# A change to a kernel

A Trainium2 kernel in Tile. Each change is traced through the code before it is run; then its result is given, and at the end why.

## The inputs

From the reference program:

~~~python
D_MODEL = 1024
BATCH = 1
SEQ = 256
DEPTH = 1
D_MIX = D_MODEL
HG_HEADS = 4
HG_DK = 128
HG_DV = 128
HG_WIDTH = HG_HEADS * HG_DV
HG_CHUNK = 64
SA_HEADS = 4
SA_HEAD_DIM = 64
SA_WIDTH = SA_HEADS * SA_HEAD_DIM
IDX_HEADS = 8
IDX_DIM = 32
IDX_TOPK_MAX = 256
IDX_TOPK_DIV = 4
Q_BLOCK = 128
CV_WIDTH = D_MIX - HG_WIDTH - SA_WIDTH
CV_WIDTH_FILTER = 31
D_FF = 4 * D_MODEL
N_MOD = 6
EPS = 1e-6
NEG_BIG = -1e30
TINY = 1e-30
IN_SIZES = (
    HG_HEADS * HG_DK,
    HG_HEADS * HG_DK,
    HG_WIDTH,
    HG_WIDTH,
    SA_WIDTH,
    SA_WIDTH,
    SA_WIDTH,
    IDX_HEADS * IDX_DIM,
    IDX_DIM,
    IDX_HEADS,
    2 * CV_WIDTH,
)
D_IN = sum(IN_SIZES)
DEPTH_2 = 2
CHUNK = 64
P_DIM = 256
MLA_HEADS = 8
MLA_NOPE = 64
MLA_ROPE = 32
MLA_V = 64
Q_LORA = 256
KV_LORA = 256
ROPE_BASE = 10000.0
SB_HEADS = 8
SB_DIM = 64
FOX_HEADS = 16
FOX_DIM = 64
D_FF_2 = ((-(-8 * D_MODEL // 3)) + 255) // 256 * 256
DEEPNORM_ALPHA = (2.0 * DEPTH_2) ** 0.25
N_EVEN = (DEPTH_2 + 1) // 2
def setup_inputs(seed=0):
    out = dict(first_inputs(seed))
    for name, value in second_inputs(seed + 1).items():
        if name != "x":
            out[name + "_2"] = value
    return out
def setup_inputs(seed=0):
    import zlib
    import numpy as np
    out = dict(_drawn_inputs(seed))
    spreads = {}
    factors = {'norm_mix_w': 5.028,
     'norm_mlp_w': 2.863,
     'hg_onorm_w': 8.0,
     'cv_b': 8.0,
     'cv_ln_w': 8.0,
     'cv_ln_b': 25.983,
     'a_q_norm_2': 8.0,
     'a_kv_norm_2': 8.0,
     'ple_b_gate_2': 8.0}
    for name, (base, spread) in spreads.items():
        noise = np.random.default_rng([zlib.crc32(name.encode()), seed]).standard_normal(out[name].shape)
        drawn = base * np.exp(spread * noise) if base else spread * noise
        out[name] = __import__('jax').numpy.asarray(drawn.astype(out[name].dtype))
    for name, factor in factors.items():
        out[name] = (out[name] * factor).astype(out[name].dtype)
    return out
~~~

## The kernel

This version passes the check below. Parts that the changes do not touch are left out, as marked.

~~~python
import math
from contextlib import ExitStack, contextmanager, nullcontext
from itertools import zip_longest
import numpy as np
import concourse.bass as bass
import concourse.tile as tile
from concourse import mybir
from concourse.masks import make_identity
F32 = mybir.dt.float32
F32R = mybir.dt.float32r
U8 = mybir.dt.uint8
AF = mybir.ActivationFunctionType
ALU = mybir.AluOpType
AX = mybir.AxisListType
PSUM = bass.MemoryType.PSUM
P = 128
T = 256
D = 1024
KT = 8
NEG = -1e30
TINY = 1e-30
ALPHA = 4.0 ** 0.25
N_MASK = 7
# ... lines 24 to 36 left out
class Net:
    def __init__(self, ctx, tc, a, out):
        self.ctx, self.tc, self.nc, self.a, self.out = ctx, tc, tc.nc, a, out
        self.const = ctx.enter_context(tc.tile_pool(name="const", bufs=1))
        self.wp = ctx.enter_context(tc.tile_pool(name="wp", bufs=1))
        self.xp = ctx.enter_context(tc.tile_pool(name="xp", bufs=1))
        self.sm = ctx.enter_context(tc.tile_pool(name="sm", bufs=4))
# ... lines 44 to 49 left out
        self.sides, self.active = [], []
        self.ends, self.extra_until, self.turn = {}, 0, 0
    def nm(self, s):
        self.uid += 1
        return f"{s}_{self.uid}"
    def ps(self, ring="ps"):
        ring = self.rings.get(ring, ring)
        return self.pp.tile([P, 512], F32, tag=ring, name=self.nm(ring), bufs=self.ring_bufs)
    def psum(self, bufs, rings={}):
        self.rings = rings
        return self.tc.tile_pool(name=self.nm("psum"), bufs=bufs, space=PSUM, reuse_waits="tile")
    def side_ps(self):
        return self.ps(self.side_ring)
    def small(self, shape, tag, bufs=4, dt=F32):
        return self.sm.tile(shape, dt, tag=tag, name=self.nm(tag), bufs=bufs)
    SPLITS, RAWS, PARTS, RAWS0, EXTRA = 5, 7, 7, 8, 3
    def mat(self, name, lead):
        m = self.a[name][lead]
        return m[0] if len(m.shape) == 3 else m
    def piece(self, name, lead, r0, r1, c0, c1, split=True):
        self.plan.append((name, lead, r0, r1, c0, c1, split))
    def _load(self, i):
        name, lead, r0, r1, c0, c1, _ = self.plan[i]
        nk, n = (r1 - r0) // P, c1 - c0
        if i < self.start_pieces and name == "ada_w":
            r = self.phase.tile([P, 1024], F32, tag="raw0", name=self.nm("raw0"), bufs=self.RAWS0)[:, :nk * n]
        else:
            r = self.wp.tile([P, 1024], F32, tag="raw", name=self.nm("raw"), bufs=self.RAWS)[:, :nk * n]
        self.nc.sync.dma_start(out=r.rearrange("p (k c) -> p k c", k=nk),
                               in_=self.mat(name, lead)[r0:r1, c0:c1].rearrange("(k p) c -> p k c", p=P))
        self.raws[i] = r
    def _split(self, i):
# ... lines 82 to 93 left out
        pool, sfx, bufs = self.wp, "", self.PARTS
# ... lines 95 to 98 left out
        hi = pool.tile([P, 1024], F32R, tag="whi" + sfx, name=self.nm("whi"), bufs=bufs)[:, :nk * n]
        lo = pool.tile([P, 1024], F32R, tag="wlo" + sfx, name=self.nm("wlo"), bufs=bufs)[:, :nk * n]
        self.split(hi, lo, r)
        self.ready[i] = cols(hi), cols(lo)
    def weight(self, *key):
        i = self.used
        assert self.plan[i][:6] == key, (self.plan[i], key)
        self.used += 1
        self.prefetch(i + 1 + self.ahead)
        return self.ready.pop(i)
    def prefetch(self, n):
        while True:
            if self.splitted < min(self.loaded, n):
                self._split(self.splitted)
                self.splitted += 1
            elif self.loaded < min(len(self.plan), max(self.splitted + self.RAWS, min(self.splitted + self.RAWS + self.RAWS0, self.start_pieces))):
                self._load(self.loaded)
                self.loaded += 1
            else:
                break
    def up_keys(self, name, lead, c0, n=256):
        if n <= P:
            return [(name, lead, 0, D, c0, c0 + n)]
        return [(name, lead, r, r + 512, c0, c0 + n) for r in (0, 512)]
    def down_keys(self, name, lead, r0, n=256, c=D):
        return [(name, lead, r, r + P, 0, c) for r in range(r0, r0 + n, P)]
    def plan_all(self, keys, split=True):
        for k in keys:
            self.piece(*k, split)
    def fetch(self, keys):
        parts = [self.weight(*k) for k in keys]
        return sum((p[0] for p in parts), []), sum((p[1] for p in parts), [])
    def up_w(self, *a, **k):
        return self.fetch(self.up_keys(*a, **k))
    def down_w(self, *a, **k):
        return self.fetch(self.down_keys(*a, **k))
    def split(self, hi, lo, src):
        self.last_hi = self.nc.scalar.copy(hi, src).ins
        self.nc.vector.tensor_tensor(lo, src, hi.bitcast(F32), op=ALU.subtract)
    @staticmethod
    def blocks(x, ks=range(KT)):
        return [x[0][:, k, :] for k in ks], [x[1][:, k, :] for k in ks]
    def ws(self, out, w, cols, x):
        wh, wl = w
        xh, xl = x
        mm = self.nc.tensor.matmul
        n = len(wh)
        for k in range(n):
            mm(out, wh[k][:, cols], xh[k], start=k == 0, stop=False)
            mm(out, wh[k][:, cols], xl[k], start=False, stop=False)
        for k in range(n):
            mm(out, wl[k][:, cols], xh[k], start=False, stop=k == n - 1)
    def as_(self, outs, x, ti, w, colss, st=True, sp=True):
        wh, wl = w
        xh, xl = x
        t = self.tsl(ti)
        mm = self.nc.tensor.matmul
# ... lines 156 to 163 left out
        return last.ins
    def rstd(self, out, var, eps, scale=1.0):
        nc = self.nc
        t = self.small([P, 1], "rs_t")
        nc.vector.tensor_scalar(t, var, scale, eps, op0=ALU.mult, op1=ALU.add)
        return nc.gpsimd.tensor_tensor(out, t, self.half, op=ALU.pow).ins
    def transpose_half(self, src, h, ring):
        p = self.ps(ring)
        for j in range(4):
            k = 4 * h + j
            self.nc.tensor.transpose(p[:, j * P:(j + 1) * P], src[:, k * P:(k + 1) * P], self.ident)
        return p.rearrange("p (k t) -> p k t", k=4)
    def tsl(self, ti):
        return slice(ti * P, (ti + 1) * P)
    def new_x(self):
        xh = self.xp.tile([P, KT, T], F32R, tag="xh", name=self.nm("xh"), bufs=2)
        xl = self.xp.tile([P, KT, T], F32R, tag="xl", name=self.nm("xl"), bufs=2)
        return xh, xl
    def square_sum(self, y):
        ss = self.small([P, 1], "n_ss")
        junk = self.big("xn", [P, D], bufs=2)
        self.nc.scalar.activation(out=junk, in_=y, func=AF.Square, accum_out=ss)
        return ss
    HALVES = (slice(0, 512), slice(512, D))
    def to_feature(self, src, ti, x, h, ring="ac"):
        ts, ks = self.tsl(ti), slice(4 * h, 4 * h + 4)
        p = self.transpose_half(src, h, ring)
        self.split(x[0][:, ks, ts], x[1][:, ks, ts], p)
# ... lines 192 to 244 left out
    def final_norm_tile(self, ti, x, g):
        rs = self.gated_residual(ti, 1)
        y = self.xtok[ti]
        for h in range(2):
            s = self.HALVES[h]
            self.nc.vector.scalar_tensor_tensor(y[:, s], y[:, s], rs, g[:, s], op0=ALU.mult, op1=ALU.mult)
            self.to_feature(y, ti, x, h)
    def load_vectors(self):
        nc, a = self.nc, self.a
        c = self.const
        self.ident = c.tile([P, P], F32, name="ident")
        make_identity(nc, self.ident)
        self.half = c.tile([P, 1], F32, name="half")
        nc.vector.memset(self.half, -0.5)
        self.ones = c.tile([P, P], F32, name="ones")
        nc.vector.memset(self.ones, 1.0)
        self.eps6 = c.tile([P, 1], F32, name="eps6")
        nc.vector.memset(self.eps6, 1e-6)
        self.sel = c.tile([P, P], F32, name="sel")
# ... lines 264 to 272 left out
    def group(self, items, name, queue):
        nc = self.nc
        rows = self.phase.tile([P, P], F32, tag="vrows", name=self.nm("vrows"), bufs=2)
# ... lines 276 to 283 left out
        def finish():
            p = self.ps()
            last = nc.tensor.transpose(p[:, :r], rows[:r, :], self.ident[:r, :r])
            t = self.const.tile([P, r], F32, name=name)
            nc.vector.tensor_copy(t, p[:, :r])
            for key, n in items:
                self.v[key] = t[:, pos[key]:pos[key] + n]
            return last.ins
        return finish
    def more_vectors(self):
# ... lines 294 to 296 left out
        cw = self.phase.tile([P, 256], F32, name="cvrows")
# ... lines 298 to 301 left out
        self.rope = c.tile([P, 2, 2, 16], F32, name="rope")
        nc.gpsimd.dma_start(out=self.rope.rearrange("p a b c -> p (a b c)"), in_=a["rope"])
        m32 = self.phase.tile([P, N_MASK * 64], mybir.dt.int32, name="m32")
        nc.gpsimd.dma_start(out=m32, in_=a["masks"])
        self.bf = c.tile([16, 1], F32, name="bf")
# ... lines 307 to 315 left out
        w4 = self.phase.tile([P, 64, 1], F32, name="cvw4")
        nc.vector.tensor_copy(w4.rearrange("p a b -> p (a b)"), p[:, :64])
        eye = self.phase.tile([P, 1, 32], F32, name="eye")
# ... lines 319 to 321 left out
        self.cvs = self.xp.tile([P, 64, 32], F32, tag="rows", name="cvs", bufs=1)
        nc.gpsimd.tensor_tensor(self.cvs, eye.to_broadcast([P, 64, 32]), w4.to_broadcast([P, 64, 32]), op=ALU.mult)
        self.mask = c.tile([P, N_MASK, 64], U8, name="masks")
        with self.tc.issue_after(self.last_f):
            nc.vector.tensor_copy(self.mask.rearrange("p a b -> p (a b)"), m32)
        self.mlamask = c.tile([P, 3 * P], F32, name="mlamask")
        nc.gpsimd.memset(self.mlamask, 0.0)
        self.carry = c.tile([P, 3 * P], F32, name="carry")
        nc.gpsimd.memset(self.carry, 1.0)
        for ti in range(2):
# ... lines 332 to 337 left out
        self.rep = c.tile([32, P], F32, name="rep")
# ... lines 339 to 342 left out
    def advance(self, n=1):
        for _ in range(n):
            while len(self.active) < self.depth and self.sides:
                self.active.append(self.sides.pop(0))
            if not self.active:
                return
            g = self.active.pop(0)
            try:
                next(g)
                self.active.append(g)
            except StopIteration:
                pass
    @staticmethod
    def together(*gens):
        for _ in zip_longest(*gens):
            pass
    def drain(self, left=0):
        while len(self.active) + len(self.sides) > left:
            self.advance()
            if not left:
                self.prefetch(min(self.splitted + 1, self.used + self.PARTS))
    def weave(self, main, steps, depth=2):
        self.depth = depth
        for _ in main:
            self.advance(steps)
    def up_units(self, w, x, p):
        for i in range(2):
            self.ws(p[:, i, :], w, slice(i * P, (i + 1) * P), x)
            if i == 0:
                yield
    def tok_units(self, w, x, p, n=256):
        for ti in range(2):
            self.as_([p[:, ti, :]], x, ti, w, [slice(0, n)])
            if ti == 0:
                yield
    def bank(self, n=256, ring="ps"):
        return self.ps(ring)[:, :2 * n].rearrange("p (c t) -> p c t", c=2)
    def big(self, tag, shape, dt=F32, bufs=1):
        return self.phase.tile(shape, dt, tag=tag, name=self.nm(tag), bufs=bufs)
    def ada(self):
        nc, c = self.nc, self.const
        cs = self.small([P, 8], "cs", bufs=1)
        nc.scalar.activation(out=cs, in_=self.v["c"], func=AF.Sigmoid)
        ca = self.small([P, 8], "ca", bufs=1)
        nc.vector.tensor_mul(ca, cs, self.v["c"])
        self.cb = c.tile([P, 8, 32], F32, name="cb")
        nc.vector.tensor_copy(self.cb, ca.unsqueeze(2).to_broadcast([P, 8, 32]))
        self.modc = c.tile([P, 4, 8], F32, name="modc")
    def plan_ada(self, m, q):
        self.plan_all(self.up_keys("ada_w", 0, m * D + q * 256), False)
# ... lines 393 to 415 left out
    def gate_bias(self, m):
        self.nc.scalar.dma_start(out=self.grow[:, m // 3, :],
                                 in_=self.a["ada_b"][0][m * D:(m + 1) * D].partition_broadcast(P))
    def load_tokens(self):
        self.xtok = []
        for ti in range(2):
            t = self.xp.tile([P, D], F32, tag="xtok", name=self.nm("xtok"), bufs=2)
            self.nc.scalar.dma_start(out=t, in_=self.a["x"][0][self.tsl(ti), :])
            self.xtok.append(t)
    def first_norm(self):
        nc = self.nc
        self.xt1 = self.big("xt", [P, KT, T])
        for ti in range(2):
            y = self.xtok[ti]
            rs = self.small([P, 1], "n_rs")
            self.norm_pow = self.rstd(rs, self.square_sum(y), 1e-6, 1.0 / D)
            xn = self.big("xn", [P, D], bufs=2)
            nc.vector.tensor_scalar(xn, y, rs, None, op0=ALU.mult)
            for h in range(2):
                nc.scalar.copy(self.xt1[:, 4 * h:4 * h + 4, self.tsl(ti)], self.transpose_half(xn, h, "ac"))
    def modulate(self, x, q):
        nc = self.nc
        xh, xl = x
        for k in (2 * q, 2 * q + 1):
            f = self.big("xf", [P, T], bufs=3)
            self.last_f = nc.vector.tensor_scalar(f, self.xt1[:, k, :], self.modc[:, 1, k:k + 1],
                                                  self.modc[:, 0, k:k + 1], op0=ALU.mult, op1=ALU.add).ins
            self.split(xh[:, k, :], xl[:, k, :], f)
    WARM = 12
    FIRST = [(2816, 296), (512, 512), (0, 512)]
    def plan_start(self):
        for m in (1, 0):
            self.plan_ada(m, 0)
        for q in range(4):
            for i, (c0, n) in enumerate(self.FIRST):
                if i < 2 and q < 3:
                    self.plan_ada(1 - i, q + 1)
                self.piece("w_in", 0, 256 * q, 256 * q + 256, c0, c0 + n)
        self.start_pieces = len(self.plan)
    def start(self):
        nc = self.nc
        z = self.zero
        banks = [[self.pp.tile([P, 512], F32, tag=f"first{i}_{j}", name=f"first{i}_{j}", bufs=1)
# ... lines 459 to 496 left out
    HP = 32 + T
# ... lines 498 to 500 left out
    ADAS = [(m, q) for m in (3, 4, 2, 5) for q in range(4)]
    def plan_mix1(self):
        ada = list(self.ADAS)
        for (kind, g, c0), n in zip(self.MIX1, self.ADA1):
            self.plan_all(self.up_keys("w_in", 0, c0))
            for _ in range(n):
                self.plan_ada(*ada.pop(0))
        assert not ada
    def lower_bound(self):
# ... lines 510 to 518 left out
        self.lb = self.const.tile([P, 4], F32, name="lb")
        nc.vector.tensor_tensor(self.lb, lbe, lbe, op=ALU.subtract)
        self.lb1 = self.const.tile([P, 4], F32, name="lb1m")
        nc.vector.tensor_scalar(self.lb1, self.lb, -1.0, 1.0, op0=ALU.mult, op1=ALU.add)
    def mix1_tiles(self):
        big = self.big
        t = self.t1 = type("Tiles", (), {})()
        t.mh, t.ml = self.new_x()
# ... lines 527 to 529 left out
        t.hp = big("hp", [P, 2, self.HP])
# ... lines 531 to 540 left out
        pair = lambda p: p.rearrange("p (c t) -> p c t", c=2)
# ... lines 542 to 558 left out
    def index_keys(self):
        nc, t = self.nc, self.t1
        p = self.ps("ac")
        nc.tensor.matmul(p[:, :T], self.rep, t.ikw[:32, :], start=True, stop=True)
        for ti in range(2):
            nc.tensor.transpose(p[:, T + ti * 40:T + ti * 40 + 40], t.ikw[:, self.tsl(ti)], self.ident[:40, :40])
        nc.scalar.copy(t.ik, p[:, :T])
        nc.vector.tensor_scalar(t.iw, p[:, T:T + 80].rearrange("p (a b) -> p a b", a=2)[:, :, 32:40], 8.0 ** -0.5,
                                None, op0=ALU.mult)
    def mix1(self, x):
        nc, big, t = self.nc, self.big, self.t1
# ... lines 570 to 599 left out
    def wait_for(self, *keys):
        while not all(k in self.got for k in keys):
            yield
    def convolve(self):
        nc, hp = self.nc, self.t1.hp
# ... lines 605 to 622 left out
        self.grow = self.xp.tile([P, 2, D], F32, tag="rows", name="grow", bufs=1)
# ... lines 624 to 627 left out
        nc, big = self.nc, self.big
        mh, ml, acc = self.t1.mh, self.t1.ml, self.cacc
# ... lines 630 to 650 left out
    def hgrn(self, g):
        nc, big, t = self.nc, self.big, self.t1
        f, kk, q, qp, vt, hg, mh, ml = t.hf, t.hk, t.hq, t.hqp, t.vt, t.hg, t.mh, t.ml
        hs = slice(2 * g, 2 * g + 2)
        at = big(f"hat{g}", [P, 4, 64])
        nc.gpsimd.memset(at, 0.0)
        def level(lv, kt, qt):
            p = self.side_ps()
            for h in range(2):
                for c in range(4):
                    ts = slice(64 * c, 64 * c + 64)
                    o = 64 * (c % 2)
                    r = 64 * (2 * h + c // 2)
                    nc.tensor.matmul(p[o:o + 64, r:r + 64], kt[:, 2 * g + h, ts], qt[:, 2 * g + h, ts],
                                     start=True, stop=True)
            nc.vector.copy_predicated(at, self.mask[:, lv:lv + 1, :].to_broadcast([P, 4, 64]),
                                      p[:, :256].rearrange("p (g i) -> p g i", g=4))
        level(0, kk, q)
# ... lines 669 to 672 left out
        for lv in range(6):
# ... lines 674 to 679 left out
            k4 = kv.rearrange("p (n two b) -> p n two b", two=2, b=b)
            nc.vector.tensor_tensor(q4[:, :, 1, :], q4[:, :, 1, :], tv[:, :, 0:1].to_broadcast([P, n, b]), op=ALU.mult)
            nc.vector.tensor_tensor(k4[:, :, 0, :], k4[:, :, 0, :], tv[:, :, 1:2].to_broadcast([P, n, b]), op=ALU.mult)
            nt = big(f"htot{g}_{lv % 2}", [P, 256 >> (lv % 2)])[:, :n]
            nc.vector.tensor_tensor(nt, tv[:, :, 0], tv[:, :, 1], op=ALU.mult)
            tot = nt
        t64 = tot.rearrange("p (h c) -> p h c", h=2)
        atf = f[:, hs, :].rearrange("p h (t i) -> p h t i", t=2)
        nc.gpsimd.memset(atf[64:128, :, :, 0:64], 0.0)
        at4 = at.rearrange("p (h t) i -> p h t i", h=2)
        nc.scalar.copy(atf[0:64, :, :, 0:64], at4[0:64])
        nc.scalar.copy(atf[64:128, :, :, 64:128], at4[64:128])
        p = self.side_ps()
        for h in range(2):
            for ti in range(2):
                r = 64 * (2 * h + ti)
                nc.tensor.matmul(p[0:64, r:r + 64], kk[:, 2 * g + h, P * ti:P * ti + 64],
                                 qp[:, 2 * g + h, P * ti + 64:P * ti + 128], start=True, stop=True)
        nc.scalar.copy(atf[0:64, :, :, 64:128], p[0:64, :256].rearrange("p (h t i) -> p h t i", h=2, t=2))
        yield
        nc.vector.tensor_tensor(qp[:, hs, 192:256], qp[:, hs, 192:256], t64[:, :, 2:3].to_broadcast([P, 2, 64]), op=ALU.mult)
        nc.vector.tensor_tensor(kk[:, hs, 0:64], kk[:, hs, 0:64], t64[:, :, 1:2].to_broadcast([P, 2, 64]), op=ALU.mult)
        for h in range(2):
            nc.tensor.matmul(p[:, 256 + P * h:256 + P * (h + 1)], kk[:, 2 * g + h, 0:P], qp[:, 2 * g + h, P:T],
                             start=True, stop=True)
        al = at.rearrange("p (h two) i -> p h (two i)", two=2)
        nc.scalar.copy(al, p[:, 256:].rearrange("p (h i) -> p h i", h=2))
        yield from self.wait_for(("hi", g), ("hg", g))
        o = q[:, hs, :]
        pv = self.bank(256, self.side_ring)
        for j in range(2):
            h = 2 * g + j
            vs = slice(P * h, P * (h + 1))
            nc.tensor.matmul(pv[:, j, 0:P], vt[:, 0, vs], atf[:, j, 0, :], start=True, stop=True)
            nc.tensor.matmul(pv[:, j, P:T], vt[:, 1, vs], atf[:, j, 1, :], start=True, stop=False)
            nc.tensor.matmul(pv[:, j, P:T], vt[:, 0, vs], al[:, j, :], start=False, stop=True)
        nc.scalar.copy(o, pv)
        rs = qp[:, hs, :]
        nc.scalar.activation(out=rs, in_=pv, func=AF.Square)
        yield
        p = self.side_ps()
        nc.tensor.matmul(p, self.ones, rs.rearrange("p h t -> p (h t)"), start=True, stop=True)
        r2 = kk[:, hs, :]
        nc.scalar.activation(out=r2, in_=p.rearrange("p (h t) -> p h t", h=2), func=AF.Ln, scale=1.0 / P, bias=self.eps6)
        nc.scalar.activation(out=r2, in_=r2, func=AF.Exp, scale=-0.5)
        for j in range(2):
            h = 2 * g + j
            nc.vector.scalar_tensor_tensor(o[:, j, :], o[:, j, :], self.v["hg_onorm_w"][:, h:h + 1], r2[:, j, :],
                                           op0=ALU.mult, op1=ALU.mult)
        nc.vector.tensor_mul(o, o, hg[:, hs, :])
        self.split(mh[:, hs, :], ml[:, hs, :], o)
    def dsa(self):
        nc, big, t = self.nc, self.big, self.t1
        iq, ik, iw, sq, sk, sv, mh, ml = t.iq, t.ik, t.iw, t.sq, t.sk, t.sv, t.mh, t.ml
        mask = big("dmask", [P, 3 * P])
        cols = (slice(0, P), slice(P, 3 * P))
        for ti in range(2):
            n = P * (ti + 1)
            sc = mask[:, cols[ti]]
            for h in range(8):
                r = 32 * (h % 4)
                p = self.side_ps()
                nc.tensor.matmul(p[:, :n], iq[r:r + 32, h // 4, self.tsl(ti)], ik[r:r + 32, :n], start=True, stop=True)
                rl = big("irl", [P, 256], bufs=2)
                nc.scalar.activation(out=rl[:, :n], in_=p[:, :n], func=AF.Relu, scale=32.0 ** -0.5)
                if h == 0:
                    nc.vector.tensor_scalar(sc, rl[:, :n], iw[:, ti, h:h + 1], None, op0=ALU.mult)
                else:
                    nc.vector.scalar_tensor_tensor(sc, rl[:, :n], iw[:, ti, h:h + 1], sc, op0=ALU.mult, op1=ALU.add)
                if h % 2:
                    yield
            nc.gpsimd.affine_select(out=sc, in_=sc, pattern=[[-1, n]], compare_op=ALU.is_ge, fill=NEG,
                                    base=ti * P, channel_multiplier=1)
            for r in range(8):
                m8 = self.small([P, 8], "m8", bufs=2)
                nc.vector.max(out=m8, in_=sc)
                nc.vector.match_replace(out=sc, in_to_replace=m8, in_values=sc, imm_value=-3e38)
                if r % 2:
                    yield
            nc.vector.tensor_scalar(sc, sc, -2e38, NEG, op0=ALU.is_gt, op1=ALU.mult)
            nc.gpsimd.affine_select(out=sc, in_=sc, pattern=[[-1, n]], compare_op=ALU.is_ge, fill=NEG,
                                    base=ti * P, channel_multiplier=1)
        yield from self.wait_for(("sv", 0))
        def logits(lg, p, j):
            nc.vector.scalar_tensor_tensor(lg, p, 0.125, mask, op0=ALU.mult, op1=ALU.add)
        for hp in range(2):
            yield from self.pair(lambda j: (sq[64 * j:64 * j + 64, hp, :], sk[64 * j:64 * j + 64, hp, :]), logits,
                                 lambda j, s: sv[:, s, 64 * (2 * hp + j):64 * (2 * hp + j) + 64], mh, ml, 4 + hp)
    COLS = (slice(0, P), slice(P, 3 * P))
    def scores(self, qk):
        p = self.side_ps()
        q, k = qk
        for ti in range(2):
            self.nc.tensor.matmul(p[:, self.COLS[ti]], q[:, self.tsl(ti)], k[:, :P * (ti + 1)], start=True, stop=True)
        return p[:, :3 * P]
    def softmax(self, lg):
        nc = self.nc
        pr = self.big("sm_p", [P, 3 * P], bufs=self.pbufs)
        mx = self.small([P, 2], "sm_m")
        su = self.small([P, 2], "sm_s")
        for ti in range(2):
            c = self.COLS[ti]
            nc.vector.tensor_reduce(mx[:, ti:ti + 1], lg[:, c], axis=AX.X, op=ALU.max, negate=True)
            nc.scalar.activation(out=pr[:, c], in_=lg[:, c], func=AF.Exp, bias=mx[:, ti:ti + 1],
                                 accum_out=su[:, ti:ti + 1])
        rc = self.small([P, 2], "sm_r")
        nc.vector.reciprocal(rc, su)
        for ti in range(2):
            c = self.COLS[ti]
            nc.vector.tensor_scalar(pr[:, c], pr[:, c], rc[:, ti:ti + 1], None, op0=ALU.mult)
        return pr
    def transposed(self, pr):
        nc = self.nc
        pt = self.side_ps()
        for b in range(3):
            nc.tensor.transpose(pt[:, b * P:(b + 1) * P], pr[:, b * P:(b + 1) * P], self.ident)
        st = self.big("av_t", [P, 3 * P], bufs=self.pbufs)
        nc.scalar.copy(st, pt[:, :3 * P])
        return st
    def values(self, sts, v, mh, ml, kt):
        nc = self.nc
        po = self.side_ps()
        o = [po[64 * j:64 * j + 64] for j in range(2)]
        for j in range(2):
            nc.tensor.matmul(o[j][:, 0:P], v(j, 0), sts[j][:, 0:P], start=True, stop=True)
        for j in range(2):
            nc.tensor.matmul(o[j][:, P:T], v(j, 0), sts[j][:, P:2 * P], start=True, stop=False)
        for j in range(2):
            nc.tensor.matmul(o[j][:, P:T], v(j, 1), sts[j][:, 2 * P:3 * P], start=False, stop=True)
        self.split(mh[:, kt, :], ml[:, kt, :], po[:, :T])
    def pair(self, qk, logits, v, mh, ml, kt, probs=None):
        ps = [self.scores(qk(j)) for j in range(2)]
        prs = []
        for j in range(2):
            if probs is None:
                lg = self.big("lg", [P, 3 * P], bufs=2)
                logits(lg, ps[j], j)
                prs.append(self.softmax(lg))
            else:
                prs.append(probs(ps[j]))
        yield
        sts = [self.transposed(pr) for pr in prs]
        yield
        self.values(sts, v, mh, ml, kt)
    def down(self, ti, xs, w, first, last):
        return self.as_(self.acc[ti], xs, ti, w, self.HALVES, st=first, sp=last)
    def new_acc(self):
        self.acc = [[self.ps("ac"), self.ps("ac")] for _ in range(2)]
    LATE = 2, 2
    def finish(self, ti):
        with self.tc.high_priority(offset=400):
            self.finish_tile(ti)
    def wout(self, name, ms, order, extra=None):
        self.new_acc()
        n = len(order)
        late = []
        for i, k in enumerate(order):
# ... lines 837 to 841 left out
            if i >= n - self.LATE[0]:
                late.append((xs, w))
            else:
                self.down(1, xs, w, i == 0, False)
        self.finish(0)
        with self.tc.issue_after(last):
# ... lines 848 to 850 left out
    def plan_wout(self, name, order):
        for k in order:
            self.plan_all(self.down_keys(name, 0, k * 256))
    def brows(self, *aps):
        t = self.xp.tile([P, 2, D], F32, tag="rows", name=self.nm("rows"), bufs=1)
        for k, ap in enumerate(aps):
            self.nc.scalar.dma_start(out=t[:, k, :], in_=ap.partition_broadcast(P))
        return [t[:, k, :] for k in range(len(aps))]
    def ff(self, n, up, name, lead):
        pend = []
        for c in range(n + 1):
            if c < n:
                cur = up(c)
            if c > 0:
# ... lines 865 to 868 left out
                if c > n - self.LATE[1]:
                    pend.append((prev, w))
                else:
                    self.down(1, prev, w, c == 1, False)
            prev = cur
        self.finish(0)
        with self.tc.issue_after(last):
            for i, (h, w) in enumerate(pend):
                self.down(1, h, w, False, i == len(pend) - 1)
        self.finish(1)
    def ff_split(self, t):
        h = self.big("ff_h", [P, 2, T], F32R, bufs=4)
        l = self.big("ff_l", [P, 2, T], F32R, bufs=4)
        self.split(h, l, t)
        return self.blocks((h, l), range(2))
    def up_pair(self, w, x):
        p = self.bank()
        for _ in self.up_units(w, x, p):
            pass
        return p
    def token_first(self, ws, x):
        ps = [self.bank() for _ in ws]
        for ti in range(2):
            for p, w in zip(ps, ws):
                self.as_([p[:, ti, :]], x, ti, w, [slice(0, 256)])
            yield ti, [p[:, ti, :] for p in ps]
    def ff_token_first(self, ts):
        out = []
        for t in ts:
            p = self.bank()
            for ti in range(2):
                for k in range(2):
                    self.nc.tensor.transpose(p[:, k, self.tsl(ti)], t[:, ti, k * P:(k + 1) * P], self.ident)
            out.append(self.ff_split(p))
        return out
    def mlp(self, x):
# ... lines 905 to 908 left out
        for ti, ps in self.token_first(ws, x):
# ... lines 910 to 913 left out
        def up(c):
            if c < 2:
                return first[c]
            p = self.up_pair(self.up_w("mlp_w1", 0, c * 256), x)
            r = self.big("ff_r", [P, 2, T], bufs=2)
            nc.scalar.activation(out=r, in_=p, func=AF.Relu)
            nc.vector.tensor_mul(r, r, p)
            return self.ff_split(r)
        self.ff(16, up, "mlp_w2", 0)
    def plan_mlp(self):
        for c in range(2):
            self.plan_all(self.up_keys("mlp_w1", 0, c * 256))
        for c in range(17):
            if 2 <= c < 16:
                self.plan_all(self.up_keys("mlp_w1", 0, c * 256))
            if c > 0:
                self.plan_all(self.down_keys("mlp_w2", 0, (c - 1) * 256))
# ... lines 931 to 935 left out
        for ti, (p1, p3) in self.token_first(ws, x):
# ... lines 937 to 939 left out
        def up(c):
            if c == 0:
                return first[0]
            p1 = self.up_pair(self.up_w("ffn_w1_2", i, c * 256), x)
            r = self.big("ff_r", [P, 2, T], bufs=2)
            nc.scalar.activation(out=r, in_=p1, func=AF.Silu)
            p3 = self.up_pair(self.up_w("ffn_w3_2", i, c * 256), x)
            nc.vector.tensor_mul(r, r, p3)
            return self.ff_split(r)
        self.ff(11, up, "ffn_w2_2", i)
    def plan_swiglu(self, i):
        for c in range(12):
            if c < 11:
                for n in ("ffn_w1_2", "ffn_w3_2"):
                    self.plan_all(self.up_keys(n, i, c * 256))
            if c > 0:
                self.plan_all(self.down_keys("ffn_w2_2", i, (c - 1) * 256))
    MIX2 = [("sbv", 0, 1568), ("cq", 0, 0), ("kv", 0, 256), ("kr", 0, 512), ("sbq", 0, 544), ("sbk", 0, 1056),
            ("uq", 0, 0), ("sbq", 1, 800), ("ukv", 0, 0), ("sbk", 1, 1312), ("sbv", 1, 1824)]
    def plan_mix2(self):
        for kind, g, c0 in self.MIX2:
            if kind == "uq":
                self.plan_all(self.down_keys("a_w_uq_2", 0, 0, c=768))
            elif kind == "ukv":
                self.plan_all(self.down_keys("a_w_ukv_2", 0, 0))
            else:
                self.plan_all(self.up_keys("a_w_in_2", 0, c0, 32 if kind == "kr" else 256))
    def latent_tile(self, p, ti, cn):
        nc = self.nc
        ss = self.small([P, 1], "n_ss")
        nc.scalar.activation(out=cn[:, ti, :], in_=p, func=AF.Square, accum_out=ss)
        rs = self.small([P, 1], "n_rs")
        self.rstd(rs, ss, 1e-6, 1.0 / 256)
        nc.vector.tensor_scalar(cn[:, ti, :], p, rs, None, op0=ALU.mult)
    def latent(self, cn, gain, tag):
        nc, big = self.nc, self.big
        pt = self.bank(256, "ac")
        for ti in range(2):
# ... lines 978 to 989 left out
        for ti in range(2):
# ... lines 991 to 1001 left out
    def mix2(self, x):
        nc, big = self.nc, self.big
        mh, ml = self.ms = self.new_x()
        x = self.blocks(x)
        W = "a_w_in_2"
# ... lines 1007 to 1014 left out
        for ti, (pv, pq) in self.token_first(ws, x):
# ... lines 1016 to 1019 left out
        for kind, g, c0 in self.MIX2[2:]:
# ... lines 1021 to 1045 left out
            if kind == "kr":
                w = self.up_w(W, 0, c0, 32)
                p = self.ps()
                self.ws(p[:32, :T], w, slice(0, 32), x)
                krf = big("krf", [32, T])
                nc.scalar.copy(krf, p[:32, :T])
                for ti in range(2):
                    nc.tensor.transpose(p[:, T + 32 * ti:T + 32 * ti + 32], krf[:, self.tsl(ti)], self.ident[:32, :32])
                kr = big("kr", [P, 2, 1, 32])
                nc.scalar.copy(kr.rearrange("p a o b -> p (a o b)"), p[:, T:T + 64])
                krr = big("krr", [P, 2, 1, 32])
                self.rotate(krr, kr, 1)
                for ti in range(2):
                    nc.vector.tensor_copy(ktk[:, ti, :, 64:96], krr[:, ti].to_broadcast([P, 8, 32]))
                yield
                continue
            w = self.up_w(W, 0, c0)
            p = self.bank()
            yield from (self.up_units if kind in ("sbq", "sbk") else self.tok_units)(w, x, p)
            hs = slice(2 * g, 2 * g + 2)
            if kind == "kv":
                cn = big("lat", [P, 2, 256], bufs=2)
# ... lines 1068 to 1070 left out
            elif kind == "sbq":
                nc.scalar.activation(out=sq[:, hs, :], in_=p, func=AF.Copy, scale=0.125)
            elif kind == "sbk":
                nc.scalar.copy(sk[:, hs, :], p)
            else:
                nc.scalar.copy(sv[:, :, 256 * g:256 * (g + 1)], p)
            if (kind, g) in (("sbk", 0), ("sbv", 1)):
                for hp in (2 * g, 2 * g + 1):
                    self.sides.append(self.sb_pair(hp, sq, sk, sv, mh, ml))
            yield
    def mla_pair(self, hp, qt, ktk, va, mh, ml):
        nc, big = self.nc, self.big
        sc = 96.0 ** -0.5
        hT = []
        for j in range(2):
            pt = self.side_ps()
            for i, src in enumerate((qt, ktk)):
                for ti in range(2):
                    nc.tensor.transpose(pt[:96, i * T + ti * P:i * T + ti * P + P], src[:, ti, 2 * hp + j, :], self.ident)
            t = big("hT", [96, 2, T], bufs=3)
            nc.scalar.copy(t, pt[:96].rearrange("p (i t) -> p i t", i=2))
            hT.append(t)
        yield
        def logits(lg, p, j):
            nc.vector.scalar_tensor_tensor(lg, p, sc, self.mlamask, op0=ALU.mult, op1=ALU.add)
        yield from self.pair(lambda j: (hT[j][:, 0, :], hT[j][:, 1, :]), logits, lambda j, s: va[:, s, 2 * hp + j, :],
                             mh, ml, hp)
    def sb_pair(self, hp, sq, sk, sv, mh, ml):
        nc, big = self.nc, self.big
        def probs(z):
            e = big("sb_e", [P, 3 * P], bufs=2)
            nc.scalar.activation(out=e, in_=z, func=AF.Abs)
            nc.scalar.activation(out=e, in_=e, func=AF.Exp, scale=-1.0)
            nc.scalar.activation(out=e, in_=e, func=AF.Ln, bias=1.0)
            nc.vector.scalar_tensor_tensor(e, z, 0.0, e, op0=ALU.max, op1=ALU.add)
            cu = big("lg", [P, 3 * P], bufs=2)
            nc.vector.tensor_tensor_scan(cu[:, ::-1], self.carry[:, ::-1], e[:, ::-1], 0.0, op0=ALU.mult, op1=ALU.add)
            nc.vector.tensor_tensor(cu, z, cu, op=ALU.subtract)
            pr = big("sm_p", [P, 3 * P], bufs=self.pbufs)
            nc.scalar.activation(out=pr, in_=cu, func=AF.Exp)
            for c in (0, 2 * P):
                nc.gpsimd.affine_select(out=pr[:, c:c + P], in_=pr[:, c:c + P], pattern=[[-1, P]],
                                        compare_op=ALU.is_gt, fill=0.0, base=0, channel_multiplier=1)
            return pr
        yield from self.pair(lambda j: (sq[64 * j:64 * j + 64, hp, :], sk[64 * j:64 * j + 64, hp, :]), None,
                             lambda j, s: sv[:, s, 64 * (2 * hp + j):64 * (2 * hp + j) + 64], mh, ml, 4 + hp, probs)
    def plan_mix3(self):
        W = "c_w_in_2"
        for g in range(2):
            self.plan_all(self.up_keys(W, 0, 2048 + 256 * g))
        self.plan_all(self.up_keys(W, 0, 3072, 16))
        for g in range(4):
            for b in (0, 1024) + ((2048,) if g > 1 else ()):
                self.plan_all(self.up_keys(W, 0, b + 256 * g))
    def mix3(self, x):
        nc, big = self.nc, self.big
        W = "c_w_in_2"
        mh, ml = self.ms = self.new_x()
        x = self.blocks(x)
        ws = [self.up_w(W, 0, 2048 + 256 * g) for g in range(2)]
        vs = [big("fxv", [P, 2, 256], bufs=3) for g in range(2)]
        for ti, ps in self.token_first(ws, x):
            for v, p in zip(vs, ps):
                nc.scalar.copy(v[:, ti, :], p)
        w = self.up_w(W, 0, 3072, 16)
        p = self.ps()
        self.ws(p[:16, :T], w, slice(0, 16), x)
        u = big("fx_u", [16, T])
        nc.vector.tensor_scalar(u, p[:16, :T], self.bf, None, op0=ALU.add)
        e = big("fx_e", [16, T])
        nc.scalar.activation(out=e, in_=u, func=AF.Abs)
        nc.scalar.activation(out=e, in_=e, func=AF.Exp, scale=-1.0)
        nc.scalar.activation(out=e, in_=e, func=AF.Ln, bias=1.0)
        nc.vector.scalar_tensor_tensor(u, u, 0.0, e, op0=ALU.min, op1=ALU.subtract)
        dc = big("fx_d", [16, T])
        nc.vector.memset(e, 1.0)
        nc.vector.tensor_tensor_scan(dc, e, u, 0.0, op0=ALU.mult, op1=ALU.add)
        dtok = big("fx_dt", [P, 2, 16])
        nd = big("fx_nd", [P, 16, T])
        def decays():
            p = self.ps("ac")
            for ti in range(2):
                nc.tensor.transpose(p[:, 16 * ti:16 * ti + 16], dc[:, self.tsl(ti)], self.ident[:16, :16])
            nc.vector.tensor_copy(dtok, p[:, :32].rearrange("p (a b) -> p a b", a=2))
            nc.vector.tensor_scalar(dc, dc, -1.0, None, op0=ALU.mult)
            nc.gpsimd.dma_start(out=nd[0:1, :, :], in_=dc)
            nc.gpsimd.partition_broadcast(nd.rearrange("p h t -> p (h t)"), nd[0:1].rearrange("p h t -> p (h t)"))
        for g in range(4):
            q = big("fxq", [P, 2, T], bufs=2)
            k = big("fxk", [P, 2, T], bufs=2)
            if g > 1:
                vs.append(big("fxv", [P, 2, 256], bufs=3))
            for i, t in enumerate((q, k) + ((vs[g],) if g > 1 else ())):
                w = self.up_w(W, 0, 1024 * i + 256 * g)
                p = self.bank()
                yield from (self.tok_units if i == 2 else self.up_units)(w, x, p)
                if i == 0:
                    nc.scalar.activation(out=t, in_=p, func=AF.Copy, scale=0.125)
                else:
                    nc.scalar.copy(t, p)
                if g == 0 and i == 0:
                    decays()
                yield
            for hp in range(2):
                self.sides.append(self.fox_pair(2 * g + hp, hp, q, k, vs[g], nd, dtok, mh, ml))
            if g >= 1:
                self.drain(2)
    def fox_pair(self, kt, hp, q, k, v, nd, dtok, mh, ml):
        nc, big = self.nc, self.big
        def logits(lg, p, j):
            h = 2 * kt + j
            db = big("fx_db", [P, 3 * P], bufs=2)
            for ti in range(2):
                c = self.COLS[ti]
                nc.gpsimd.tensor_scalar(db[:, c], nd[:, h, :P * (ti + 1)], dtok[:, ti, h:h + 1], None, op0=ALU.add)
            for c in (0, 2 * P):
                nc.gpsimd.affine_select(out=db[:, c:c + P], in_=db[:, c:c + P], pattern=[[-1, P]],
                                        compare_op=ALU.is_ge, fill=NEG, base=0, channel_multiplier=1)
            nc.vector.tensor_tensor(lg, p, db, op=ALU.add)
        yield from self.pair(lambda j: (q[64 * j:64 * j + 64, hp, :], k[64 * j:64 * j + 64, hp, :]), logits,
                             lambda j, s: v[:, s, 64 * (2 * hp + j):64 * (2 * hp + j) + 64], mh, ml, kt)
    def ple_proj(self, xs, w):
        out = []
        for ti in range(2):
            o = self.big("ple_o", [P, D], bufs=2)
            for s in self.HALVES:
                p = self.ps()
                self.as_([p], xs, ti, w, [s])
                self.nc.scalar.copy(o[:, s], p)
            out.append(o)
        return out
    def plan_ple(self, i):
        for c in range(4):
            self.plan_all(self.up_keys("ple_w_gate_2", i, c * 256))
    def ple(self, x, i, pp, row):
        nc, big = self.nc, self.big
        last = i == 1
        x = self.blocks(x)
        if not last:
            nx = self.new_x()
        for h in range(2):
            ws = [self.up_w("ple_w_gate_2", i, 512 * h + 256 * c) for c in range(2)]
            for ti in range(2):
                s = self.HALVES[h]
                y = self.xtok[ti]
                p = self.ps()
                for c in range(2):
                    self.as_([p[:, 256 * c:256 * (c + 1)]], x, ti, ws[c], [slice(0, 256)])
                t = big("ff_r", [P, 512], bufs=2)
                nc.vector.tensor_add(t, p, row[:, s])
# ... lines 1221 to 1223 left out
                if last:
                    nc.sync.dma_start(out=self.out[0][self.tsl(ti), s], in_=y[:, s])
                else:
                    self.to_feature(y, ti, nx, h)
        return None if last else nx
    @contextmanager
    def more_parts(self, name):
        self.extra_until, self.ahead = self.ends[name], self.SPLITS + self.EXTRA
        yield
        self.extra_until, self.ahead = 0, self.SPLITS
    def new_phase(self, name):
        return self.tc.tile_pool(name=name, bufs=1, reuse_waits="tile")
    def sigmoid_tables(self):
        self.tc.keep_in_program_order(self.nc.scalar.preload_act_table_set("sigmoid_and_others"))
    def exp_log_tables(self):
        self.tc.keep_in_program_order(self.nc.scalar.preload_act_table_set("natural_log_exp_and_others"))
# ... lines 1240 to 1259 left out
def run_block1(n):
# ... lines 1261 to 1280 left out
    n.drain()
    ms = n.t1.mh, n.t1.ml
    mix.__exit__(None, None, None)
    with n.new_phase("mlp") as n.phase, n.more_parts("mlp"):
        fg = n.big("fg", [P, D])
        n.nc.scalar.dma_start(out=fg, in_=n.a["final_norm_w"].partition_broadcast(P))
        x = n.new_x()
        n.finish_tile = lambda ti: n.mlp_norm_tile(ti, x)
        n.wout("w_out", ms, [3, 2, 0, 1])
        y = []
        def finish(ti):
            if not y:
                y.append(n.new_x())
            n.final_norm_tile(ti, y[0], fg)
        n.finish_tile = finish
# ... lines 1296 to 1317 left out
        def finish(ti):
            if not y:
                y.append(n.new_x())
            n.ln_tile(ti, y[0], *rows2)
# ... lines 1322 to 1324 left out
def body(tc, a, out):
    with ExitStack() as ctx:
        n = Net(ctx, tc, a, out)
        plan(n)
        x = run_block1(n)
        x = run_layer(n, 0, x)
        run_layer(n, 1, x)
_INS = ['x', 'c', 'ada_w', 'ada_b', 'norm_mix_w', 'norm_mlp_w', 'w_in', 'hg_lb_logits', 'hg_onorm_w', 'cv_w', 'cv_b',
# ... lines 1333 to 1335 left out
_OUTS = [((1, 256, 1024), 'float32')]
def kernel(**inputs):
# ... lines 1338 to 1348 left out
    for name, arr in named.items():
        arrays[f"in_{name}_dram"] = arr
        args[name] = nc.dram_tensor(f"in_{name}_dram", arr.shape, _mybir.dt.from_np(arr.dtype), kind="ExternalInput").ap()
    outs = []
    for i, (shape, dtype) in enumerate(_OUTS):
        dt = _mybir.dt.from_np(_np.dtype(dtype))
        outs.append(nc.dram_tensor(f"out_{i}_dram", shape, dt, kind="ExternalOutput").ap())
# ... lines 1356 to 1361 left out
~~~

## The check

Each version is built for the chip and then run in the instruction-level simulator with its race detector on. The run must end, and the outputs must be finite and agree with the reference within bounds. A version can fail by a data race, a semaphore race, a deadlock, NaN or inf, wrong values, a read of memory that it has not written, or a refusal by the build. The simulator fills memory that was never written with NaN and refuses most reads of bytes that still belong to an earlier tile. Tile gives a tile its slot at its first write; tiles of one tag take their slots in the order in which the code first writes them, while other ready work may be reordered; a deadlock over slots is found when the kernel is built.

## Change 1, to the kernel above

~~~diff
--- before.py
+++ after.py
@@ -766,11 +766,13 @@
             yield from self.pair(lambda j: (sq[64 * j:64 * j + 64, hp, :], sk[64 * j:64 * j + 64, hp, :]), logits,
                                  lambda j, s: sv[:, s, 64 * (2 * hp + j):64 * (2 * hp + j) + 64], mh, ml, 4 + hp)
     COLS = (slice(0, P), slice(P, 3 * P))
-    def scores(self, qk):
+    def scores(self, q, k, bias=None):
         p = self.side_ps()
-        q, k = qk
+        mm = self.nc.tensor.matmul
+        if bias:
+            mm(p[:, :3 * P], *bias, start=True, stop=False)
         for ti in range(2):
-            self.nc.tensor.matmul(p[:, self.COLS[ti]], q[:, self.tsl(ti)], k[:, :P * (ti + 1)], start=True, stop=True)
+            mm(p[:, self.COLS[ti]], q[:, self.tsl(ti)], k[:, :P * (ti + 1)], start=not bias, stop=ti == 1 or not bias)
         return p[:, :3 * P]
     def softmax(self, lg):
         nc = self.nc
@@ -808,7 +810,7 @@
             nc.tensor.matmul(o[j][:, P:T], v(j, 1), sts[j][:, 2 * P:3 * P], start=False, stop=True)
         self.split(mh[:, kt, :], ml[:, kt, :], po[:, :T])
     def pair(self, qk, logits, v, mh, ml, kt, probs=None):
-        ps = [self.scores(qk(j)) for j in range(2)]
+        ps = [self.scores(*qk(j)) for j in range(2)]
         prs = []
         for j in range(2):
             if probs is None:
@@ -1146,15 +1148,25 @@
         nc.vector.memset(e, 1.0)
         nc.vector.tensor_tensor_scan(dc, e, u, 0.0, op0=ALU.mult, op1=ALU.add)
         dtok = big("fx_dt", [P, 2, 16])
-        nd = big("fx_nd", [P, 16, T])
+        nd = big("fx_nd", [64, 3 * P], F32R)
+        nc.vector.memset(nd.bitcast(F32), 0.0)
+        pick = big("fx_pick", [64, 16], F32R)
+        for r in (0, 32):
+            nc.vector.tensor_copy(pick[r:r + 32, :], self.ident[r:r + 32, r:r + 16])
+        causal = big("fx_causal", [P, 3 * P])
+        nc.gpsimd.memset(causal, 0.0)
+        for c in (0, 2 * P):
+            nc.gpsimd.affine_select(out=causal[:, c:c + P], in_=causal[:, c:c + P], pattern=[[-1, P]],
+                                    compare_op=ALU.is_ge, fill=NEG, base=0, channel_multiplier=1)
         def decays():
             p = self.ps("ac")
             for ti in range(2):
                 nc.tensor.transpose(p[:, 16 * ti:16 * ti + 16], dc[:, self.tsl(ti)], self.ident[:16, :16])
             nc.vector.tensor_copy(dtok, p[:, :32].rearrange("p (a b) -> p a b", a=2))
-            nc.vector.tensor_scalar(dc, dc, -1.0, None, op0=ALU.mult)
-            nc.gpsimd.dma_start(out=nd[0:1, :, :], in_=dc)
-            nc.gpsimd.partition_broadcast(nd.rearrange("p h t -> p (h t)"), nd[0:1].rearrange("p h t -> p (h t)"))
+            hi = nd[0:16, P:3 * P]
+            nc.scalar.activation(out=hi, in_=dc, func=AF.Copy, scale=-1.0)
+            nc.vector.scalar_tensor_tensor(nd[32:48, P:3 * P], dc, -1.0, hi.bitcast(F32), op0=ALU.mult, op1=ALU.subtract)
+            nc.vector.tensor_copy(nd[:, 0:P], nd[:, P:2 * P])
         for g in range(4):
             q = big("fxq", [P, 2, T], bufs=2)
             k = big("fxk", [P, 2, T], bufs=2)
@@ -1172,23 +1184,19 @@
                     decays()
                 yield
             for hp in range(2):
-                self.sides.append(self.fox_pair(2 * g + hp, hp, q, k, vs[g], nd, dtok, mh, ml))
+                self.sides.append(self.fox_pair(2 * g + hp, hp, q, k, vs[g], nd, pick, causal, dtok, mh, ml))
             if g >= 1:
                 self.drain(2)
-    def fox_pair(self, kt, hp, q, k, v, nd, dtok, mh, ml):
-        nc, big = self.nc, self.big
+    def fox_pair(self, kt, hp, q, k, v, nd, pick, causal, dtok, mh, ml):
         def logits(lg, p, j):
-            h = 2 * kt + j
-            db = big("fx_db", [P, 3 * P], bufs=2)
             for ti in range(2):
                 c = self.COLS[ti]
-                nc.gpsimd.tensor_scalar(db[:, c], nd[:, h, :P * (ti + 1)], dtok[:, ti, h:h + 1], None, op0=ALU.add)
-            for c in (0, 2 * P):
-                nc.gpsimd.affine_select(out=db[:, c:c + P], in_=db[:, c:c + P], pattern=[[-1, P]],
-                                        compare_op=ALU.is_ge, fill=NEG, base=0, channel_multiplier=1)
-            nc.vector.tensor_tensor(lg, p, db, op=ALU.add)
-        yield from self.pair(lambda j: (q[64 * j:64 * j + 64, hp, :], k[64 * j:64 * j + 64, hp, :]), logits,
-                             lambda j, s: v[:, s, 64 * (2 * hp + j):64 * (2 * hp + j) + 64], mh, ml, kt)
+                self.nc.vector.scalar_tensor_tensor(lg[:, c], p[:, c], dtok[:, ti, 2 * kt + j:2 * kt + j + 1], causal[:, c],
+                                                    op0=ALU.add, op1=ALU.add)
+        def qk(j):
+            r, h = slice(64 * j, 64 * j + 64), 2 * kt + j
+            return q[r, hp, :], k[r, hp, :], (pick[:, h:h + 1].to_broadcast([64, P]), nd)
+        yield from self.pair(qk, logits, lambda j, s: v[:, s, 64 * (2 * hp + j):64 * (2 * hp + j) + 64], mh, ml, kt)
     def ple_proj(self, xs, w):
         out = []
         for ti in range(2):
~~~

### Trace

1. The diff, hunk by hunk.
- `scores`: takes an optional `bias`, writes it by a matmul over `p[:, :384]` of a `side_ps` bank, and then accumulates the score matmuls onto it.
- `pair`: unpacks `qk(j)`, which holds two or three items.
- `mix3` setup: `fx_nd` becomes [64, 384] F32R with a VectorE memset through an F32 view. New tiles are `fx_pick` [64, 16] F32R and `fx_causal` [128, 384] F32.
- `decays`: the negation, DMA and broadcast go. A hi/lo split of -dc goes into partitions 0:16 and 32:48 of `nd`, followed by a copy inside `nd`.
- `fox_pair`: `fx_db` and its GpSimd work go. One `scalar_tensor_tensor` runs per token tile, and `qk` returns `pick` broadcast and `nd`.

2. Other callers. `dsa`, `mla_pair` and `sb_pair` return two items, so `bias` is None. Then `start=not bias` is True and `stop=ti == 1 or not bias` is True, which are the old flags.

3. PSUM flags with bias. The bias matmul has `start=True` and writes 128 partitions, columns 0:384 (1536 bytes, one bank). The Trainium skill, "PSUM — Partial Sum Buffer", states that a first matmul clears the bank's written-bits on its quadrants and sets them on its own columns, and that later matmuls without the flag add where the bit is set.
- ti=0 adds onto columns 0:128 and ti=1 adds onto 128:384. Both ranges have their bits set.
- Does j=1 clear j=0's bits? `p = self.side_ps()` gives a second live tile in another bank, so it does not.
- ti=0 ends with `stop=False`. The same page says the last flag has no effect on the data.

4. TensorE neighbours within one bank.
- For j=0 the bias operands `pick` and `nd` lie on partitions 0:64, and `q[0:64]`, `k[0:64]` do too. All three matmuls use row tile 0.
- For j=1, `r = slice(64, 128)`. The bias matmul still reads partitions 0:64 (row tile 0), and the next instruction `mm(p[:, 0:128], q[64:128...], k[64:128...], start=False)` uses row tile 64.
- Both write the same bank, all four quadrants, and overlapping columns 0:128.
- Are they kept apart? The Trainium skill, "TensorE: Matmul & The Clock Gate", states that matmuls start and end in program order, but that matmuls in distinct row groups run concurrently, a few nanoseconds apart.
- The PSUM page adds that different row tiles may not access one bank at the same time, that software must synchronise them, and that two such writes collide.
- Tile gives two TensorE instructions only queue order, and `scores` has no wait or other instruction between them.
- Before the change each scores bank was written by one row tile only, since j=0 and j=1 had separate banks.
- The exposure first arises at kt=0, j=1 and repeats for kt=0..7. This suspicion does not close: two unordered writes reach one bank.

5. Values of the bias. `pick[0:32]` = `ident[0:32, 0:16]`, so row h has a 1 in column h. `pick[32:64]` = `ident[32:64, 32:48]`, so row 32+h has a 1 in column h. All 64 rows are written.
- For h = 2·kt+j, running 0..15, the output is `nd[h, c] + nd[32+h, c]` on every partition.
- `hi` = rounded(-dc), and lo = `dc*-1 - hi`. The sum is -dc.
- Columns 128:384 hold keys 0:256. The final copy puts keys 0:128 into columns 0:128, matching `COLS`.
- Old logits: p + (-dc[key] + dtok) with a causal fill. New logits: (p - dc[key] + dtok) + causal. These agree apart from rounding order.
- `dtok` comes from `dc` unnegated in both versions.

6. Unwritten bytes. The matmul contracts all 64 rows of `nd`, so rows 16:32 and 48:64 must be finite even with weight 0. `nc.vector.memset(nd.bitcast(F32), 0.0)` writes the whole tile first. `causal` is memset whole before the two `affine_select` calls. Block 0:128 and block 256:384 are the diagonal blocks, and 128:256 stays 0, as it did in `db`. `decays()` runs at g=0, i=0, before any `fox_pair` is appended.

7. Operand legality.
- `scalar_tensor_tensor(nd[32:48], dc, -1.0, hi...)` has both SBUF inputs starting at partition 0, so it avoids the different-quadrant case. The output starts at 32, a quadrant start, on 16 partitions. The Trainium skill does not say whether the builder accepts that shift.
- `tensor_copy(nd[:, 0:P], nd[:, P:2P])` has disjoint source and destination, so the two-port overlap hazard is absent.
- `logits` has one PSUM tensor input, an SBUF pointer scalar and `causal`, with the SBUF operands starting at partition 0.
- The bias matmul is F32R on both operands, with a zero-step stationary operand. `nd` is consumed as F32R, but some of its bytes are written through an F32 view. The Trainium skill does not say whether the builder accepts either form, so a refusal remains possible and unproven.
- The group mixes an F32R matmul with F32 ones. Both accumulate fp32 into PSUM.

8. Removed work. The DMA into `nd[0:1]`, the broadcast and the `fx_db` ring go, along with their waits. Their only consumers were the removed `logits` lines. The new VectorE chain (memset, lo, copy) and the ScalarE `hi` write touch tracked tiles, so Tile orders them by data. The two GpSimd selects on `causal` follow the memset on the same tile and carry the same dependency.

9. Space and slots. `fx_nd` falls from 16384 to 1536 bytes per partition and `fx_db` (3072) goes. `causal` adds 1536 and `pick` adds 64, so SBUF use shrinks. PSUM requests per pair stay at two score tiles. The ring setup in `__init__` and `run_layer` is left out, and the order of first writes per tag is unchanged.

10. Weighing. Values, initialisation and space close. A build refusal over the broadcast F32R weight or the F32 memset would come first, but no printed line or skill page establishes it. The fault of step 4 follows from the printed code on every schedule: for odd heads, the row-tile-0 bias matmul and the row-tile-64 score matmul write one PSUM bank with only queue order between them. The forecast is a PSUM bank conflict reported as a data race at the first `fox_pair`, j=1.

Verdict before the run: it fails with a data race (chance of passing: 27 in 100).

### Result

The version failed with a data race.

~~~text
PsumBankConflict: PSUM bank conflict (core 0): PE WRITE(ac_1419_8359) and the earlier PE WRITE(ac_1419_8359) both use PSUM bank 2, partitions 0-31, and nothing orders them: the earlier instruction is PE instruction #5102 and engine PE is only synchronized with PE instructions through #5074. PSUM collision: two Tensor Engine matmuls from different row tiles (stationary operands at SBUF partitions 0 and 64, tiling mode 64x128) write the same PSUM bank quadrant (partitions 0-127 and 0-127) without ordering. The PE array runs different row tiles of one tiling mode concurrently; on trn2 this is NRT error 1004 (PSUM_COLLISION) at 4 or more fp32 columns per matmul and silently wrong sums at 1-2 columns.
Prior Instruction I-8360 :  PE Matmult out=[dt.float32@ac_1419_8359_set:[[512, 128], [1, 384]]] in=[dt.float32r@fx_nd_1389_8170_set:[[384, 64], [1, 384]], dt.float32r@fx_pick_1390_8172_set+1:[[16, 64], [0, 128]]] start_tensor_calc=True stop_tensor_calc=False tile_size=(64, 128) tile_position=(0, 0) 
Current Instruction I-8361 :  PE Matmult out=[dt.float32@ac_1419_8359_set:[[512, 128], [1, 128]]] in=[dt.float32@fxk_1393_8184_set+32768:[[512, 64], [1, 128]], dt.float32@fxq_1392_8183_set+32768:[[512, 64], [1, 128]]] start_tensor_calc=False stop_tensor_calc=False tile_size=(64, 128) tile_position=(64, 0) 
~~~

## Trying a fix

Step 4 found it: I-8360 (`fx_nd`, `fx_pick`, tile position (0, 0)) and I-8361 (`fxk`, `fxq` at +32768, position (64, 0)) both write `ac_1419_8359`, bank 2. The repair must put odd heads' bias operands on partitions 64:128.

~~~diff
--- before.py
+++ after.py
@@ -1149,8 +1149,8 @@
         nc.vector.tensor_tensor_scan(dc, e, u, 0.0, op0=ALU.mult, op1=ALU.add)
         dtok = big("fx_dt", [P, 2, 16])
-        nd = big("fx_nd", [64, 3 * P], F32R)
+        nd = big("fx_nd", [P, 3 * P], F32R)
         nc.vector.memset(nd.bitcast(F32), 0.0)
-        pick = big("fx_pick", [64, 16], F32R)
-        for r in (0, 32):
+        pick = big("fx_pick", [P, 16], F32R)
+        for r in (0, 32, 64, 96):
             nc.vector.tensor_copy(pick[r:r + 32, :], self.ident[r:r + 32, r:r + 16])
         causal = big("fx_causal", [P, 3 * P])
@@ -1167,4 +1167,5 @@
             nc.scalar.activation(out=hi, in_=dc, func=AF.Copy, scale=-1.0)
             nc.vector.scalar_tensor_tensor(nd[32:48, P:3 * P], dc, -1.0, hi.bitcast(F32), op0=ALU.mult, op1=ALU.subtract)
+            nc.vector.tensor_copy(nd[64:128, P:3 * P], nd[0:64, P:3 * P])
             nc.vector.tensor_copy(nd[:, 0:P], nd[:, P:2 * P])
         for g in range(4):
@@ -1196,5 +1197,5 @@
         def qk(j):
             r, h = slice(64 * j, 64 * j + 64), 2 * kt + j
-            return q[r, hp, :], k[r, hp, :], (pick[:, h:h + 1].to_broadcast([64, P]), nd)
+            return q[r, hp, :], k[r, hp, :], (pick[r, h:h + 1].to_broadcast([64, P]), nd[r])
         yield from self.pair(qk, logits, lambda j, s: v[:, s, 64 * (2 * hp + j):64 * (2 * hp + j) + 64], mh, ml, kt)
     def ple_proj(self, xs, w):
~~~

All three matmuls of a bank now share one row tile, 0 for j=0 and 64 for j=1, so queue order suffices. The upper halves of `nd` and `pick` hold the same rows, and both tiles keep their bytes per partition. The new risk is the 64-partition copy from partition 0 to 64. The accuracy of the hi/lo bias was hidden by the race and remains open, but the split makes agreement likely. Chance of passing: 86 in 100.

The patched version passed the check.

The pass confirms that with odd heads' bias operands on partitions 64:128 the conflict is gone, and that the outputs computed with the hi/lo bias agree with the reference within bounds; the patched version was not run on a chip. The patch cures the fault and keeps the whole change. It costs one more VectorE copy in `decays`, two more to fill `pick`, and `nd` and `pick` on 128 partitions instead of 64. The "must" of the try was too strong: ordering the two writes, or keeping them in separate banks, would also meet the rule, though neither was run.

## Why change 1 failed

The rule comes from the message: row tiles of one tiling mode run concurrently, so queue order does not keep their writes to one bank quadrant apart. The Trainium skill, "PSUM — Partial Sum Buffer", agrees, and by that rule a chip would report error 1004 for writes this wide. In the original `scores`, both matmuls into a bank came from one row tile, which protected them.

The trace in hindsight. The forecast was right. Step 4 decided it, including the first place, kt=0, j=1, which the message confirms with `fx_pick` at `+1`. The result settles the doubts of step 7: the build accepted the zero-step F32R operand (`[0, 128]` in I-8360), the memset through the F32 view and the write to `nd[32:48]`. The patched version keeps all three, and its pass supports steps 3 and 5 in the simulator only. Step 9's slot remark rested on the ring setup in left-out lines. Step 6 erred in one detail that does not bear on the result: columns 128:256 of `db` were not 0 but held `nd` plus `dtok`, and were only left unmasked. No second fault was named.

To carry over. When a matmul with fewer than 128 contraction rows writes a PSUM bank quadrant that other matmuls also write, accumulating or not and even at other columns, compare its operands' start partition with theirs, for every index that shifts it. Different row tiles of one tiling mode are not kept apart by queue order.
